# A change to a kernel

A Trainium2 kernel in raw Bass. Each change is traced through the code before it is run; then its result is given, and at the end why.

## The inputs

From the reference program:

~~~python
D_MODEL = 2048
BATCH = 1
SEQ = 256
DEPTH = 1
GRID_W = 64
CTX_LEN = 256
N_MIXERS = 2
S5_GROUP = 16
S5_GROUPS = D_MODEL // S5_GROUP
S5_STATE = 64
S5_DT_MIN = 0.001
S5_DT_MAX = 0.1
HG_HEADS = 16
HG_DK = D_MODEL // HG_HEADS
HG_DV = D_MODEL // HG_HEADS
HG_CHUNK = 32
MLP_HIDDEN = 4 * D_MODEL
NORM_EPS = 1e-6
DEPTH_2 = 2
CONV_DIM = D_MODEL // 2
CONV_GROUPS = 8
CONV_GROUP_DIM = CONV_DIM // CONV_GROUPS
CONV_WIDTH = 31
CONV_PAD = (CONV_WIDTH - 1) // 2
SGU_DIM = D_MODEL // 2
SGU_HEADS = 8
SGU_HEAD_DIM = SGU_DIM // SGU_HEADS
CHUNK = 128
IN_DIM = 2 * CONV_DIM + 2 * SGU_DIM
MIX_DIM = CONV_DIM + SGU_DIM
FNET_GROUPS = 8
FNET_GROUP_DIM = D_MODEL // FNET_GROUPS
D_FF = ((8 * D_MODEL + 3 * 256 - 1) // (3 * 256)) * 256
N_EVEN = (DEPTH_2 + 1) // 2
N_ODD = DEPTH_2 // 2
RMS_EPS = 1e-6
LN_EPS = 1e-5
_first_inputs = second_inputs
_narrow_inputs = second_inputs
_drawn_inputs = setup_inputs
def setup_inputs(seed=0):
    out = dict(first_inputs(seed))
    for name, value in second_inputs(seed + 1).items():
        if name != "x":
            out[name + "_2"] = value
    return out
def setup_inputs(seed=0):
    import zlib
    import numpy as np
    out = dict(_drawn_inputs(seed))
    spreads = {}
    factors = {}
    for name, (base, spread) in spreads.items():
        noise = np.random.default_rng([zlib.crc32(name.encode()), seed]).standard_normal(out[name].shape)
        drawn = base * np.exp(spread * noise) if base else spread * noise
        out[name] = __import__('jax').numpy.asarray(drawn.astype(out[name].dtype))
    for name, factor in factors.items():
        out[name] = (out[name] * factor).astype(out[name].dtype)
    return out
~~~

## The kernel

This version passes the check below. Parts that the changes do not touch are left out, as marked.

~~~python
from contextlib import ExitStack
import numpy as np
import concourse.bass as bass
from concourse import mybir
F32 = mybir.dt.float32
F32R = mybir.dt.float32r
I32 = mybir.dt.int32
ALU = mybir.AluOpType
ACT = mybir.ActivationFunctionType
AX = mybir.AxisListType
P = 128
D = 2048
KT = D // P
TOK = 256
# ... lines 15 to 21 left out
UK, UN = 4, 512
SLOTS = 4
NT = UN // P
HALF = TOK // 2 + 1
EPS = 1e-6
LN_EPS = 1e-5
ds = bass.ds
def dft_tables():
    n = np.arange(TOK)
    ang = 2.0 * np.pi * ((n[:, None] * n[None, :]) % TOK) / TOK
    cos, sin = np.cos(ang) / np.sqrt(TOK), np.sin(ang) / np.sqrt(TOK)
    channels = [t[dt * P:(dt + 1) * P, 0:HALF] for t in (cos, sin) for dt in range(2)]
    odd = -sin[0:P]
    odd[0] = cos[P]
    sign = -np.ones((P, 1))
# ... lines 37 to 45 stand in the diff
    sel_c = np.zeros((P, 2, P // 2), np.float32)
    for g in range(P):
        sel_g[g, g % 2, g // 2] = 1.0
    for r in range(P):
        g, h = divmod(r, GRP)
        sel_c[r, g % 2, (g // 2) * GRP + h] = 1.0
    eye = np.tile(np.eye(GRP, dtype=np.float32), (GT, 1))
    eye_c = np.tile(np.eye(NCH, dtype=np.float32), (P // NCH, 1))
    group = np.repeat(np.eye(GT, dtype=np.float32), GRP, axis=0)
    spread = np.tile(np.eye(GRP, dtype=np.float32), (GT, L))
    return np.concatenate([sel_g.reshape(P, P), sel_c.reshape(P, P), eye, eye_c, group, spread], axis=1)
# ... lines 57 to 64 left out
def two_layer_kernel(nc, a, out):
    ctx = ExitStack()
    with ctx:
        def sem(name):
            return ctx.enter_context(nc.semaphore(name))
        size_of = {F32: 4, F32R: 4, I32: 4}
        class Region:
            def __init__(self, start, end):
                self.at, self.end = start, end
            def __call__(self, name, shape, dt=F32):
                n = size_of[dt] * int(np.prod(shape[1:]))
                t = nc.alloc_sbuf_tensor_at(name, shape, dt, offset=self.at)
                self.at += (n + 31) // 32 * 32
                assert self.at <= self.end, (name, self.at - self.end)
                return t
        KB = 1024
        whole = Region((nc.sbuf_base + 63) // 64 * 64, nc.sbuf_usable_end)
# ... lines 82 to 89 stand in the diff
        work_at = whole.at
        cols, at = {}, 0
        for name, n in [("b_mod", 64), ("mix_post", 16), ("mlp_pre", 16), ("mlp_post", 16), ("s5_d", 16),
                        ("mix_g", 32), ("ffn_g", 32), ("final_g", 16), ("fnet_b", 16), ("dw_b", 8),
                        ("cln_g", 8), ("cln_b", 8), ("sln_g", 8), ("sln_b", 8), ("dw_w", 248)]:
# ... lines 95 to 97 left out
        s5 = Region(work_at, whole.end)
# ... lines 99 to 132 left out
        adarow = s5("adarow", [P, UN])
# ... lines 134 to 160 left out
        w_hi = gm("w_hi", [P, SLOTS, UK * UN], F32R)
        w_lo = gm("w_lo", [P, SLOTS, UK * UN], F32R)
# ... lines 163 to 167 left out
        tmp = gm("tmp", [P, 2, NT, TOK])
        rs = gm("rs", [P, 2, TOK])
# ... lines 170 to 177 left out
        QZ = 8 * KB
        wsr = Region(hid_at + QZ, hid_at + QZ + 4 * KB)("wsr", [P, 8, P])
        wst = Region(hid_at + QZ + 4 * KB, hid_at + 2 * QZ)("wst", [P, 8, P])
        vt = Region(hid_at + 3 * QZ, y_at)("vt", [P, 2, 8, P])
        W_CONV, PAD = 31, 15
        CONV_POOL = 2
        pad_w = TOK + 2 * PAD
        conv_in = Region(y_at, y_at + 16 * KB)("conv_in", [P, 8, pad_w])
        conv_sq = Region(y_at, y_at + QZ)("conv_sq", [P, 8, TOK])
        sgub = Region(y_at + 15 * KB, y_at + 16 * KB)("sgub", [8, P])
# ... lines 188 to 192 left out
        acc = ctx.enter_context(nc.psum_tensor("acc", [P, 8, 512], F32))
        ps = [acc[:, i, :] for i in range(8)]
# ... lines 195 to 248 left out
        REST = FF % (KT * P) // UN
# ... lines 250 to 253 left out
        w_ab_in, w_ab_out, w_fnet = wv(a["ab_w_in_2"][0]), wv(a["ab_w_out_2"][0]), wv(a["fnet_w_out_2"][0])
# ... lines 255 to 258 left out
        AB_IN = (MLP[0] + 32 * MLP_PARTS, MLP[1] + 8 * MLP_PARTS)
        AB_OUT = (AB_IN[0] + 32, AB_IN[1] + 8)
        FFN0 = (AB_OUT[0] + 16, AB_OUT[1] + 4)
        FFN_UNITS, FFN_BLOCKS = 48 * FULL + 8 * REST + 4 * REST, 12 * FULL + 2 * REST + 4
        FNET = (FFN0[0] + FFN_UNITS, FFN0[1] + FFN_BLOCKS)
        FFN1 = (FNET[0] + 16, FNET[1] + 4)
        UNITS, BLOCKS = FFN1[0] + FFN_UNITS, FFN1[1] + FFN_BLOCKS
        HID0, HID1 = 4 * MLP_PARTS, 4 * MLP_PARTS + 4 * FULL + REST
        CH = 4
# ... lines 268 to 284 stand in the diff
            def __init__(self, n, block, post, gain, shift, sq, to_xin):
                self.n, self.block, self.post, self.gain, self.shift = n, block, post, gain, shift
                self.sq, self.to_xin = sq, to_xin
                self.xn = NCK * [0, 1, 3, 5].index(n)
                self.x0 = X_SEAM.get(n)
# ... lines 290 to 300 left out
        def GEMM_SP(sp):
            def unit(u, slot, src, k, col, early=None):
                if early is not None and early < SLOTS:
                    sp.wait_ge(ada_unit, ADA_UNITS - SLOTS + early + 1)
                else:
                    sp.wait_ge(lo_ready, u - (SLOTS - 1))
                sp.dma_start(raw[:, slot, :, :], src[:, ds(k * UK, UK), ds(col, UN)]).then_inc(raw_ready[slot], 16)
            def block_(u, src, col, k0=0):
                for k in range(4):
                    unit(u + k, k, src, k0 + k, col)
            for k in range(4):
                unit(k, k, w_glu, k, 0, early=k)
            block_(4, w_glu, D)
# ... lines 314 to 317 left out
            def glu(i):
                block_(8 * i, w_glu, i * UN)
                block_(8 * i + 4, w_glu, i * UN + D)
            with sp.Fori(1, 4) as i:
                glu(i)
            with sp.Fori(0, MLP_PARTS) as q:
                with sp.Fori(0, 4) as i:
                    block_(32 * q + (4 * i + MLP[0]), w_in, q * (4 * UN) + i * UN)
                with sp.Fori(0, 4) as i:
                    block_(32 * q + (4 * i + (MLP[0] + 16)), w_out, i * UN, q * 4)
            with sp.Fori(0, 2) as i:
                block_(8 * i + AB_IN[0], w_ab_in, i * UN)
                block_(8 * i + (AB_IN[0] + 4), w_ab_in, i * UN + D // 2)
            with sp.Fori(0, 4) as i:
                block_(4 * i + (AB_IN[0] + 16), w_ab_in, i * UN + D)
            sp.wait_ge(conv_in_ready, 1)
# ... lines 334 to 341 stand in the diff
                        block_(48 * q + (8 * i + base), w_gate[l], q * (4 * UN) + i * UN)
                        block_(48 * q + (8 * i + (base + 4)), w_up[l], q * (4 * UN) + i * UN)
                    with sp.Fori(0, 4) as i:
                        block_(48 * q + (4 * i + (base + 32)), w_down[l], i * UN, q * 4)
                b2 = base + 48 * FULL
                with sp.Fori(0, REST) as i:
                    block_(8 * i + b2, w_gate[l], i * UN + FULL * 4 * UN)
                    block_(8 * i + (b2 + 4), w_up[l], i * UN + FULL * 4 * UN)
                b3 = b2 + 8 * REST
                for v in range(4 * REST):
                    unit(b3 + v, v % SLOTS, w_down[l], 4 * FULL + v % REST, v // REST * UN)
            ffn(0, FFN0[0])
            block_(FNET[0], w_fnet, 0)
            sp.wait_ge(x_rs, 3)
            sp.dma_start(dft[:, :], a["c_dft"]).then_inc(dft_in, 16)
            with sp.Fori(1, 4) as i:
                block_(4 * i + FNET[0], w_fnet, i * UN)
            ffn(1, FFN1[0])
            for t in range(4):
                dh, th = divmod(t, 2)
                sp.wait_ge(final_sb, t + 1)
                sp.dma_start(out[0, th * P:(th + 1) * P, dh * (D // 2):(dh + 1) * (D // 2)],
# ... lines 364 to 370 stand in the diff
                    pe.wait_ge(folded, blk - 1)
                for k in range(units):
                    slot = (slot0 + k) % SLOTS
                    if ready is not None:
                        ready(k)
                    pe.wait_ge(lo_ready, u + (k + 1))
# ... lines 377 to 388 stand in the diff
            def hid_from(part):
                return lambda k: pe.wait_ge(hid_ready, part + (k + 2))
            def seam(s):
                pe.wait_ge(folded, s.block - 1)
                if s.post:
                    for c in range(NCK):
                        pe.wait_ge(y_sq, NCK * s.n + c + 1)
                        for k in range(CH * c, CH * (c + 1)):
                            ins = pe.matmul(ps[0][:, 0:TOK], ones, s.sq[:, k, :], start=(k == 0), stop=(k == KT - 1))
                    ins.then_inc(y_sum, 1)
                for c in range(NCK):
                    pe.wait_ge(x_sq, NCK * s.n + c + 1)
                    for k in range(CH * c, CH * (c + 1)):
                        ins = pe.matmul(ps[1][:, 0:TOK], ones, s.sq[:, k, :], start=(k == 0), stop=(k == KT - 1))
                ins.then_inc(x_sum, 1)
            def mixer():
                pe.wait_ge(folded, AB_OUT[1])
                pe.wait_ge(sgu_in, 32)
# ... lines 407 to 444 stand in the diff
                def channels(g):
                    pe.wait_ge(f_even, g // 2 + 1)
                    if g >= 2:
                        pe.wait_ge(f1_sb, g - 1)
                    o = ps[2 * (g % 2)]
                    for dt in range(2):
                        pe.matmul(o[:, 0:HALF], hf[:, 2 * g + dt, 0:P], dft_c[:, dt, :], start=(dt == 0), stop=(dt == 1))
                    for dt in range(2):
                        pe.matmul(o[:, TOK:TOK + HALF], odd[:, 2 * g + dt, :], dft_c[:, 2 + dt, :],
                                  start=(dt == 0), stop=False, skip_group_check=True)
                    for dt in range(2):
                        ins = pe.matmul(o[0:1, TOK:TOK + HALF], hf[:, 2 * g + dt, P:P + 1], dft_c[:, dt, :],
                                        start=False, stop=(dt == 1), skip_group_check=True)
                    ins.then_inc(f1_done, 1)
                def tokens(g):
# ... lines 460 to 462 left out
                    for k in range(2):
                        o = ps[4 + g % 2][:, k * TOK:(k + 1) * TOK]
                        for t in range(2):
                            ins = pe.matmul(o, tmp[:, g % 2, t, k * P:(k + 1) * P], dft_t[:, t, :], start=(t == 0), stop=(t == 1))
# ... lines 467 to 472 left out
            def ffn(base, n, hid0):
                u0, b0 = base
                def sum_of_squares():
                    pe.wait_ge(x_red, n)
                    for part in range(2):
                        ins = pe.matmul(ps[4][:, 0:TOK], ones, conv_tmp[:, part, :], start=(part == 0), stop=(part == 1))
                    ins.then_inc(x_sum, 1)
                def gate_up(u, blk):
                    block_(u, blk, 0, hid)
                    block_(u + 4, blk + 1, 1, hid)
                def down(q):
                    with pe.Fori(0, 2) as i:
                        for j in range(2):
                            block_(48 * q + (8 * i + (u0 + 32 + 4 * j)), 12 * q + (2 * i + (b0 + 8 + j)), j, xin,
                                   hid_from(4 * q + hid0))
                block_(u0, b0, 0, hid, xin_from(X_SEAM[n]), between=sum_of_squares)
                pe.wait_ge(x_ms, n + 1)
                block_(u0 + 4, b0 + 1, 1, hid)
                with pe.Fori(1, 4) as i:
                    gate_up(8 * i + u0, 2 * i + b0)
                down(0)
                with pe.Fori(1, FULL) as q:
                    with pe.Fori(0, 4) as i:
# ... lines 496 to 498 left out
                with pe.Fori(0, REST) as i:
                    gate_up(8 * i + u1, 2 * i + b1)
                u2, b2 = u1 + 8 * REST, b1 + 2 * REST
                for c in range(4):
                    block_(u2 + REST * c, b2 + c, c % 2, xin, hid_from(hid0 + 4 * FULL), REST, REST * c % SLOTS)
            def transpose_x_rows(b):
# ... lines 505 to 507 left out
                for k in range(8):
                    for t in range(2):
                        o = ps[4 * (1 - b) + k // 2]
                        ins = pe.transpose(o[:, k % 2 * TOK + t * P:k % 2 * TOK + (t + 1) * P],
                                           x_rows[:, t, (8 * b + k) * P:(8 * b + k + 1) * P], ident)
# ... lines 513 to 516 left out
            for b in range(8):
                if b in (3, 4):
                    pe.wait_ge(x_turned, b - 2)
                block_(4 * b, b, b % 2, xin, z_from if b == 0 else None,
                       between=(lambda b=b: transpose_x_rows(b - 2)) if b in (2, 3) else None)
            seam(SEAMS[0])
            with pe.Fori(0, MLP_PARTS) as q:
                with pe.Fori(0, 2) as i:
                    for j in range(2):
                        block_(32 * q + (8 * i + (MLP[0] + 4 * j)), 8 * q + (2 * i + (MLP[1] + j)), j, xin, xin_from(X_SEAM[0]))
                with pe.Fori(0, 2) as i:
                    for j in range(2):
                        block_(32 * q + (8 * i + (MLP[0] + 16 + 4 * j)), 8 * q + (2 * i + (MLP[1] + 4 + j)), j, hid, hid_from(4 * q))
            seam(SEAMS[1])
            with pe.Fori(0, 4) as i:
# ... lines 532 to 540 stand in the diff
            with pe.Fori(0, 2) as i:
                for j in range(2):
                    block_(8 * i + (FNET[0] + 4 * j), 2 * i + (FNET[1] + j), j, xin,
                           lambda k: pe.wait_ge(f_lo, 2 * (k + 1)))
            ffn(FFN1, 4, HID1)
            seam(SEAMS[5])
            for t in range(4):
                dh, th = divmod(t, 2)
                for k in range(8):
                    pe.wait_ge(xn_ready, SEAMS[5].xn + 2 * dh + k // 4 + 1)
                    ins = pe.transpose(ps[2 * t + k // 4][:, k % 4 * P:(k % 4 + 1) * P], hf[:, 8 * dh + k, th * P:(th + 1) * P], ident)
                ins.then_inc(final_tr, 1)
        def first_high_parts(act, slots):
            for slot in slots:
                act.wait_ge(raw_ready[slot], 16 * (ADA_UNITS // SLOTS + 1))
                act.activation(w_hi[:, slot, :], raw[:, slot, :, :].rearrange("p k n -> p (k n)"), ACT.Copy).then_inc(hi_ready, 1)
        def first_low_parts(dve, slots):
            for slot in slots:
                dve.wait_ge(hi_ready, slot + 1)
                dve.tensor_tensor(w_lo[:, slot, :], raw[:, slot, :, :].rearrange("p k n -> p (k n)"),
                                  w_hi[:, slot, :].bitcast(F32), ALU.subtract).then_inc(lo_ready, 1)
        def GEMM_ACT(act):
            def split_unit(u, slot, dma, early=False):
                act.wait_ge(raw_ready[slot], dma)
                if not early:
                    act.wait_ge(pe_unit, u - (SLOTS - 1))
                act.activation(w_hi[:, slot, :], raw[:, slot, :, :].rearrange("p k n -> p (k n)"), ACT.Copy).then_inc(hi_ready, 1)
            ADA_DMA = ADA_UNITS // SLOTS
            def split(grp, early=False, slots=range(SLOTS)):
                for slot in slots:
                    split_unit(4 * grp + slot, slot, 16 * grp + 16 * (ADA_DMA + 1), early)
            def seam(s):
                if s.post:
                    for c in range(NCK):
                        act.wait_ge(*((y_added, c + 2) if s.n == 0 else (folded, s.block - NCK + c + 1)))
                        act.activation(s.sq[:, CH * c:CH * (c + 1), :], y[:, CH * c:CH * (c + 1), :], ACT.Square).then_inc(y_sq, 1)
                    act.wait_ge(y_ms, s.n + 1)
                    act.activation(rs[:, 0, :], rs[:, 0, :], ACT.Sqrt).then_inc(y_root, 1)
# ... lines 579 to 581 left out
                act.activation(rs[:, 1, :], rs[:, 1, :], ACT.Sqrt).then_inc(x_root, 1)
                if s.to_xin:
                    for c in range(NCK):
                        act.wait_ge(xn_ready, s.xn + c + 1)
                        if s.shift:
                            for k in range(CH * c, CH * (c + 1)):
# ... lines 588 to 590 left out
                        act.activation(xin[:, CH * c:CH * (c + 1), 0:TOK], hf[:, CH * c:CH * (c + 1), :], ACT.Copy).then_inc(xin_hi, 1)
            def join_raw(n, grp, blk):
                gain, k0 = RAW_GAIN[n], X_SEAM[n]
                for c in range(NCK):
                    split(grp + 1 + c)
                    act.wait_ge(folded, blk + c + 1)
                    for k in range(CH * c, CH * (c + 1)):
                        ins = act.activation(hid[:, k, 0:TOK], xr[:, k, :], ACT.Identity, scale=gain(k))
                    ins.then_inc(xin_hi, 1)
                    act.activation(y[:, CH * c:CH * (c + 1), :], xr[:, CH * c:CH * (c + 1), :], ACT.Square).then_inc(x_sq, 1)
                act.wait_ge(x_ms, n + 1)
                act.activation(rs[:, 1, :], rs[:, 1, :], ACT.Sqrt).then_inc(x_root, 1)
            def hidden(blk, chunk, half, dst):
                act.wait_ge(folded, blk + 1)
                act.activation(dst[:, ds(CH * chunk, CH) if not isinstance(chunk, int) else slice(CH * chunk, CH * (chunk + 1)), 0:TOK],
                               tmp[:, half], ACT.Copy).then_inc(hid_hi, 1)
            def square_x(s, c):
                act.wait_ge(*((x_new, NCK * s.n + c + 1) if s.post else (folded, s.block - NCK + c + 1)))
                act.activation(s.sq[:, CH * c:CH * (c + 1), :], xr[:, CH * c:CH * (c + 1), :], ACT.Square).then_inc(x_sq, 1)
            def ffn(base, s):
                g0, b0 = base[0] // 4, base[1]
                def gate_up(grp, blk, chunk):
                    split(grp + 1)
                    act.wait_ge(folded, blk + 1)
                    act.activation(tmp[:, 0], tmp[:, 0], ACT.Silu).then_inc(gate_act, 1)
# ... lines 616 to 634 left out
            def copy_x(b):
                act.wait_ge(x_rows_tr, b + 1)
                act.activation(xr[:, 8 * b:8 * b + 8, :].rearrange("p k t -> p (k t)"),
                               acc[:, 4 * (1 - b):4 * (1 - b) + 4, :].rearrange("p b n -> p (b n)"), ACT.Copy).then_inc(x_turned, 1)
            act.wait_ge(z_lo, KT)
            act.wait_ge(ada_done, 1)
            for i in range(4):
                for g in (2 * i + 1, 2 * i + 2):
# ... lines 643 to 646 left out
                    if g == 2 * i + 2:
# ... lines 648 to 650 left out
                        act.activation(tmp[:, 1], sums[1], ACT.Sigmoid).then_inc(folded, 1)
# ... lines 652 to 654 left out
            with act.Fori(0, MLP_PARTS) as q:
                with act.Fori(0, 2) as i:
                    for j in range(2):
# ... lines 658 to 660 left out
                        act.activation(tmp[:, j], sums[j], ACT.Relu).then_inc(relu_done, 1)
                        hidden(8 * q + (2 * i + (MLP[1] + j)), 2 * i + j, j, hid)
                with act.Fori(0, 4) as i:
# ... lines 664 to 666 left out
            for j in range(8):
                split(G + 1 + j)
                if j in (0, 2):
                    continue
                place, func = {1: (8, ACT.Sigmoid), 3: (12, ACT.Sigmoid)}.get(j, (4 * j, ACT.Gelu))
                act.wait_ge(pe_unit, AB_IN[0] + 4 * j + 4)
                act.wait_ge(folded, AB_IN[1] + j)
# ... lines 674 to 701 stand in the diff
            for g in range(9):
                if g < 8:
                    act.wait_ge(f1_done, g + 1)
                    if g >= 2:
                        act.wait_ge(f2_done, g - 1)
                    src, dst = ps[2 * (g % 2)], tmp[:, g % 2, 0:2, :]
                    act.activation(dst[:, :, 0:HALF], src.rearrange("p (a t) -> p a t", a=2)[:, :, 0:HALF], ACT.Copy)
                    act.activation(dst[:, 0, HALF:TOK], src[:, P - 1:0:-1], ACT.Copy)
                    act.activation(dst[:, 1, HALF:TOK], src[:, TOK + P - 1:TOK:-1], ACT.Identity, scale=dft_sign).then_inc(f1_sb, 1)
                if g:
                    act.wait_ge(f2_done, g)
                    act.activation(xin[:, 2 * g - 2:2 * g, 0:TOK], ps[4 + (g - 1) % 2].rearrange("p (k t) -> p k t", k=2), ACT.Copy).then_inc(f_hi, 1)
# ... lines 714 to 716 left out
            for t in range(4):
                act.wait_ge(final_tr, t + 1)
                act.activation(out_rows[:, t, :], acc[:, 2 * t:2 * t + 2, :].rearrange("p b n -> p (b n)"), ACT.Copy).then_inc(final_sb, 1)
        def GEMM_DVE(dve):
            MUL, ADD, SUB = ALU.mult, ALU.add, ALU.subtract
            def split(grp, slots=range(SLOTS)):
                for slot in slots:
                    dve.wait_ge(hi_ready, 4 * grp + (slot + 1))
                    dve.tensor_tensor(w_lo[:, slot, :], raw[:, slot, :, :].rearrange("p k n -> p (k n)"),
                                      w_hi[:, slot, :].bitcast(F32), SUB).then_inc(lo_ready, 1)
            def fold(units_done, half, dst):
                dve.wait_ge(pe_unit, units_done)
                dve.tensor_copy(dst, sums[half]).then_inc(folded, 1)
            def fold_into(units_done, blk, half, dst):
                dve.wait_ge(pe_unit, units_done)
                dve.wait_ge(folded, blk)
                dve.tensor_tensor(dst, dst, sums[half], ADD).then_inc(folded, 1)
            def chunk(c):
                return slice(CH * c, CH * (c + 1)) if isinstance(c, int) else ds(CH * c, CH)
            def rest(dst, src, k, done):
                return dve.tensor_tensor(dst[:, k, TOK:2 * TOK], src, dst[:, k, 0:TOK].bitcast(F32), SUB).then_inc(done, 1)
            def rsqrt(n, src, part, ms, root, done, width, eps):
                dve.tensor_scalar(rs[:, part, :], src, 1.0 / width, eps, MUL, ADD).then_inc(ms, 1)
                dve.wait_ge(root, n)
                dve.reciprocal(rs[:, part, :], rs[:, part, :]).then_inc(done, 1)
                dve.wait_ge(done, n)
            def seam(s):
                n = s.n
                if s.post:
                    dve.wait_ge(y_sum, n + 1)
                    rsqrt(n + 1, ps[0][:, 0:TOK], 0, y_ms, y_root, y_rs, D, EPS)
                    for c in range(NCK):
                        for k in range(CH * c, CH * (c + 1)):
                            ins = dve.scalar_tensor_tensor(y[:, k, :], y[:, k, :], s.post(k), rs[:, 0, :], MUL, MUL)
                        ins.then_inc(y_normed, 1)
                        dve.wait_ge(y_normed, NCK * n + c + 1)
                        dve.tensor_tensor(xr[:, chunk(c), :], xr[:, chunk(c), :], y[:, chunk(c), :], ADD).then_inc(x_new, 1)
                dve.wait_ge(x_sum, n + 1)
                rsqrt(n + 1, ps[1][:, 0:TOK], 1, x_ms, x_root, x_rs, D, EPS)
                for c in range(NCK + 1):
# ... lines 757 to 760 left out
                    if c and s.to_xin:
                        dve.wait_ge(xin_hi, s.x0 + c)
                        rest(xin, hf[:, chunk(c - 1), :], chunk(c - 1), xin_ready)
            def fourier(s):
# ... lines 765 to 767 left out
                def even_odd(c):
# ... lines 769 to 773 left out
                    dve.tensor_tensor(odd[:, chunk(c), 1:P], low, high, SUB).then_inc(f_odd, 1)
# ... lines 775 to 787 left out
            def join_raw(n, units, blk, bias):
                gain, grp = RAW_GAIN[n], units // 4
                for c in range(NCK):
                    split(grp + 1 + c, range(SLOTS if c < NCK - 1 else SLOTS - 1))
                    if bias:
                        dve.wait_ge(pe_unit, units + 4 * c + 4)
                        dve.wait_ge(folded, blk + c)
# ... lines 795 to 801 left out
                    dve.wait_ge(xin_hi, X_SEAM[n] + c + 1)
                    for k in range(CH * c, CH * (c + 1)):
                        ins = dve.scalar_tensor_tensor(hid[:, k, TOK:2 * TOK], xr[:, k, :], gain(k), hid[:, k, 0:TOK].bitcast(F32), MUL, SUB)
                    ins.then_inc(xin_ready, 1)
# ... lines 806 to 811 left out
            def ffn(base, s, hid0, gate0):
# ... lines 813 to 815 left out
                def gate_up(grp, blk, n, gate, c):
# ... lines 817 to 819 left out
                    dve.wait_ge(folded, blk)
                    dve.tensor_tensor(tmp[:, 0], sums[0], rstd, MUL).then_inc(folded, 1)
                    split(grp + 2, (0,))
                    dve.wait_ge(gate_act, gate + 1)
                    dve.tensor_tensor(tmp[:, 0], tmp[:, 0], rstd, MUL).then_inc(scaled, 1)
# ... lines 825 to 827 left out
                    dve.tensor_tensor(tmp[:, 1], sums[1], tmp[:, 0], MUL).then_inc(folded, 1)
# ... lines 829 to 856 left out
            with dve.Fori(0, 4) as i:
# ... lines 858 to 862 left out
                dve.tensor_tensor(y[:, chunk(i), :], tmp[:, 0], tmp[:, 1], MUL).then_inc(y_added, 1)
# ... lines 864 to 867 left out
            with dve.Fori(0, MLP_PARTS) as q:
                with dve.Fori(0, 2) as i:
                    for j in range(2):
# ... lines 871 to 874 left out
                        dve.scalar_tensor_tensor(tmp[:, j], sums[j], 0.0, tmp[:, j], ALU.max, MUL).then_inc(folded, 1)
                        hidden(n, 2 * i + j, j, hid)
                dve.wait_ge(y_zero, 1)
                with dve.Fori(0, 2) as i:
                    for j in range(2):
                        split(8 * q + (2 * i + (G + 5 + j)))
                        fold_into(32 * q + (8 * i + (MLP[0] + 20 + 4 * j)), 8 * q + (2 * i + (MLP[1] + 4 + j)), j, y[:, chunk(2 * i + j), :])
            seam(SEAMS[1])
            G = AB_IN[0] // 4
            def convolve(tiles, first, last):
                if first == 0:
                    for k in tiles:
                        dve.tensor_scalar(z[:, k, :], conv_in[:, k, 0:TOK], par[:, cols["dw_w"] + k:cols["dw_w"] + k + 1],
                                          par[:, cols["dw_b"] + k:cols["dw_b"] + k + 1], MUL, ADD).then_inc(conv_dve, 1)
                    first = 1
                before = (4 - CONV_POOL) * W_CONV if tiles[0] > CONV_POOL else 0
                with dve.Fori(first, last) as w:
                    for n, k in enumerate(tiles):
                        x, c = conv_in[:, k, ds(w, TOK)], par[:, ds(8 * w + (cols["dw_w"] + k), 1)]
                        dve.wait_ge(conv_dve, len(tiles) * w + (before + n + 1 - len(tiles)))
                        dve.scalar_tensor_tensor(z[:, k, :], x, c, z[:, k, :], MUL, ADD).then_inc(conv_dve, 1)
            first_half, second_half = range(CONV_POOL, 4), range(4, 8)
            for j in range(8):
# ... lines 898 to 901 left out
                if j == 2:
                    dve.wait_ge(conv_in_ready, 1)
                    dve.wait_ge(pad_zero, 1)
                    convolve(first_half, 0, 16)
                if j == 3:
                    convolve(first_half, 16, W_CONV)
                if j == 4:
                    dve.wait_ge(folded, AB_IN[1] + 4)
# ... lines 910 to 949 stand in the diff
            dve.wait_ge(f2_done, 8)
            join_raw(4, FNET[0], FNET[1], pcol("fnet_b"))
            ffn(FFN1, SEAMS[5], HID1, HID1 - HID0)
            seam(SEAMS[5])
        def GEMM_POOL(pool):
# ... lines 955 to 965 left out
            for w in range(W_CONV):
                for k in range(CONV_POOL):
                    x, c = conv_in[:, k, w:w + TOK], par[:, cols["dw_w"] + 8 * w + k:cols["dw_w"] + 8 * w + k + 1]
                    if w == 0:
                        pool.tensor_scalar(z[:, k, :], x, c, par[:, cols["dw_b"] + k:cols["dw_b"] + k + 1],
                                           ALU.mult, ALU.add).then_inc(conv_pool, 1)
                    else:
                        pool.wait_ge(conv_pool, step - 1)
                        pool.tensor_scalar(conv_tmp[:, step % 2, :], x, c, None, ALU.mult).then_inc(conv_mul, 1)
                        pool.wait_ge(conv_mul, step + 1 - CONV_POOL)
                        pool.tensor_tensor(z[:, k, :], z[:, k, :], conv_tmp[:, step % 2, :], ALU.add).then_inc(conv_pool, 1)
# ... lines 977 to 980 left out
        BLOCK_COL = {MOD[b][v]: (1 - v) * D + b * UN for b in range(4) for v in range(2)}
        BLOCK_COL.update({m: 2 * D + n * UN for n, m in enumerate(ADA)})
        def ada_units(queue, m, units=range(UK)):
            col = BLOCK_COL[m]
            for k in units:
                if m:
                    queue.wait_ge(ada_unit, 4 * m + (k - 3))
                queue.dma_start(raw[:, k, :, :], w_mod[:, k * UK:(k + 1) * UK, col:col + UN]).then_inc(raw_ready[k], 16)
        @block.sync
        def _(sp):
            sp.dma_start(consts[:, :], a["c_main"]).then_inc(const_in, 16)
# ... lines 992 to 999 left out
            def load_xs(half):
                for s in range(2):
                    sp.dma_start(xs[s * NCH:(s + 1) * NCH, :, :], xch[s][:, 4 * half:4 * half + 4, :]).then_inc(xs_in, 16)
# ... lines 1003 to 1046 left out
        def _(pe):
# ... lines 1048 to 1053 left out
            pe.transpose(ps[7][:, 0:2 * KT], crow[:, :], ident[0:2 * KT, 0:2 * KT]).then_inc(cond_tr, 1)
            def transpose_parameters():
# ... lines 1056 to 1058 left out
                pe.transpose(ps[7][:, 0:3 * KT], prows[0:3 * KT, 4, :], ident[0:3 * KT, 0:3 * KT]).then_inc(par_tr, 1)
# ... lines 1060 to 1221 left out
        def _(act):
# ... lines 1223 to 1231 left out
            act.activation(cond[:, :, 47:49], ps[7][:, 0:2 * KT].rearrange("p (q k) -> p k q", q=2), ACT.Copy).then_inc(cond_ready, 1)
# ... lines 1233 to 1250 left out
            def copy_adarow(n, m):
# ... lines 1252 to 1254 left out
                act.activation(adarow[:, :], ps[0][:, :], ACT.Copy).then_inc(ada_sb, 1)
            def square_x(half):
                act.wait_ge(xs_in, 32 * (half + 1))
                for j in range(4):
                    act.activation(xs[:, j, :], xs[:, j, :], ACT.Square, accum_out=rstd_x[:, 4 * half + j:4 * half + j + 1]).then_inc(xs_sq, 1)
# ... lines 1260 to 1264 left out
            def copy_lam_powers(n):
                if n:
                    act.wait_ge(e_sb, 4 * n)
                act.activation(ps[5][:, 256:400].rearrange("p (r b m) -> p r b m", r=2, b=CB), lp[:, :, n * CB:(n + 1) * CB, :], ACT.Copy).then_inc(lpp_sb, 1)
            def copy_r8(n):
                act.activation(r8[:, :, 1:2 * NCH], r8all[:, n * CB:(n + 1) * CB].unsqueeze(2).broadcast_to([P, CB, 2 * NCH - 1]), ACT.Copy).then_inc(r8_sb, 1)
            def copy_e(n):
                if n:
                    act.wait_ge(v_done, n)
                for q in range(4):
                    act.wait_ge(e_tr, 4 * n + (q + 1))
                    act.activation(ew[:, :, :, :].rearrange("p r b m -> p (r b m)")[:, q * 512:(q + 1) * 512],
                                   ps[3 + 2 * (q % 2)], ACT.Copy).then_inc(e_sb, 1)
            def copy_modulation(b):
                act.wait_ge(ada_col, b + 1)
                act.wait_ge(c_sel, (1, 3, 6, 8)[b])
                act.activation(mraw[:, b, :], ps[3][:, 256:272], ACT.Copy).then_inc(mod_raw, 1)
            def copy_spread(n):
                act.wait_ge(mod_tr, n + 1)
                act.wait_ge(c_sel, min(n + 2, KT))
                act.activation(modt[:, :], ps[3][:, 288:320], ACT.Copy).then_inc(mod_t, 1)
# ... lines 1286 to 1313 left out
            def copy_output(n):
                act.wait_ge(z_tr, n + 1)
                act.activation(xin[:, n:n + 1, 0:TOK].rearrange("p o (c i) -> p (o i) c", i=L),
                               ps[7][:, 256:512].rearrange("p (i c) -> p i c", i=L), ACT.Copy).then_inc(z_hi, 1)
# ... lines 1318 to 1327 left out
            act.activation(par2[:, :], ps[7][:, 0:3 * KT], ACT.Copy).then_inc(par_sb, 1)
# ... lines 1329 to 1335 left out
            act.activation(rstd_x[:, :], rstd_x[:, :], ACT.Sqrt).then_inc(rstd_root, 1)
# ... lines 1337 to 1387 left out
        def _(dve):
# ... lines 1389 to 1403 left out
            dve.tensor_copy(arow[:, 2, :].rearrange("r (s p) -> r s p", s=2),
                            ldt[:, :].unsqueeze(2).broadcast_to([P, 2, NST])).then_inc(ldt_wide, 1)
# ... lines 1406 to 1555 left out
            def modulation(c, b):
# ... lines 1557 to 1565 left out
                tt(mrhs[:, 4 * b:4 * b + 4, :].rearrange("p n (c g) -> p (n c) g", g=GT),
                   mcol[:, :, :, :].rearrange("p n a q -> p (n a q)").unsqueeze(2).broadcast_to([P, 16, GT]),
                   group.unsqueeze(1).broadcast_to([P, 16, GT]), MUL).then_inc(mod_sb, 1)
            def finish(n):
                dve.wait_ge(z_hi, n + 1)
                vw = lambda v: v.rearrange("p o (c i) -> p (o i) c", i=L)
                tt(vw(xin[:, n:n + 1, TOK:2 * TOK]), ps[7][:, 256:512].rearrange("p (i c) -> p i c", i=L),
                   vw(xin[:, n:n + 1, 0:TOK].bitcast(F32)), SUB).then_inc(z_lo, 1)
# ... lines 1574 to 1585 left out
            dve.reciprocal(rstd_x[:, :], rstd_x[:, :]).then_inc(rstd_ready, 1)
# ... lines 1587 to 1746 left out
    arrays.update(c_main=main_consts(), c_s5=s5_consts(), c_dft=dft_tables())
# ... lines 1748 to 1754 left out
~~~

## The check

Each version is built for the chip and then run in the instruction-level simulator with its race detector on. The run must end, and the outputs must be finite and agree with the reference within bounds. A version can fail by a data race, a semaphore race, a deadlock, NaN or inf, wrong values, a read of memory that it has not written, or a refusal by the build. The simulator fills memory that was never written with NaN and refuses most reads of bytes that still belong to an earlier tile.

## Change 1, to the kernel above

~~~diff
--- before.py
+++ after.py
@@ -37,9 +37,10 @@
     sign[0] = 1.0
     return np.ascontiguousarray(np.concatenate(channels + [cos[0:P], odd, sign], axis=1)).astype(np.float32)
 def main_consts():
-    c = np.zeros((P, 2 * P), np.float32)
+    c = np.zeros((P, 2 * P + 16), np.float32)
     c[:, :P] = np.eye(P)
-    c[:, P:] = 1.0
+    c[:, P:2 * P] = 1.0
+    c[:, 2 * P + 7] = 1.0
     return c
 def s5_consts():
     sel_g = np.zeros((P, 2, P // 2), np.float32)
@@ -82,8 +83,9 @@
         raw = whole("raw", [P, SLOTS, UK, UN])
         xin_at = whole.at
         xin = whole("xin", [P, KT, 2 * TOK], F32R)
-        consts = whole("consts", [P, 2 * P])
+        consts = whole("consts", [P, 2 * P + 16])
         ident, ones = consts[:, 0:P], consts[:, P:2 * P]
+        one_column = [consts[:, 2 * P + 7 - k:2 * P + 15 - k] for k in range(8)]
         par = whole("par", [P, 4 * P])
         ada = whole("ada", [P, 4 * KT])
         rstd_x = whole("rstd_x", [64, L])
@@ -268,17 +270,18 @@
         NCK = KT // CH
         X_SEAM = {0: 0, 1: NCK, 2: 3 * NCK, 4: 4 * NCK}
         X_MIX = 2 * NCK
+        MIX_ORDER = (2, 3, 0, 1)
         (hi_ready, lo_ready, pe_unit, x_turned, folded, gate_act, relu_done, hid_hi, hid_ready, y_added, y_zero, x_rows_in,
          x_rows_tr, coef_ready, xin_hi, xin_ready, y_sq, y_sum, y_ms, y_root, y_rs, y_normed, x_new, x_sq, x_sum,
          x_ms, x_root, x_rs, xn_ready, xn_shifted, pad_zero, conv_in_ready, conv_in2_ready, conv_dve,
-         conv_pool, conv_mul, conv_mean, conv_centred, conv_sqd, conv_var, conv_ms, conv_root, conv_rs, conv_normed,
+         conv_pool, conv_mul, conv_mean, conv_centred, conv_sqd, conv_var, conv_ms, conv_root, conv_rs, conv_bc, conv_normed,
          conv_out, v_mean, v_mu, v_centred, v_sqd, v_var, v_ms, v_root, v_rs, v_scaled, v_out, v_tr,
          v_sb, sgu_in, ws_tr, ws_sb, mixed, gated, dft_in, f1_done, f1_sb, f2_done, f_hi, f_lo, f_odd, f_even, final_tr, final_sb,
          x_red, scaled, out_done) = (sem(n) for n in """
             hi_ready lo_ready pe_unit x_turned folded gate_act relu_done hid_hi hid_ready y_added y_zero x_rows_in x_rows_tr
             coef_ready xin_hi xin_ready y_sq y_sum y_ms y_root y_rs y_normed x_new x_sq x_sum x_ms x_root x_rs
             xn_ready xn_shifted pad_zero conv_in_ready conv_in2_ready conv_dve conv_pool conv_mul conv_mean
-            conv_centred conv_sqd conv_var conv_ms conv_root conv_rs conv_normed conv_out v_mean v_mu
+            conv_centred conv_sqd conv_var conv_ms conv_root conv_rs conv_bc conv_normed conv_out v_mean v_mu
             v_centred v_sqd v_var v_ms v_root v_rs v_scaled v_out v_tr v_sb sgu_in ws_tr ws_sb mixed gated dft_in
             f1_done f1_sb f2_done f_hi f_lo f_odd f_even final_tr final_sb x_red scaled out_done""".split())
         class Seam:
@@ -334,8 +337,9 @@
             sp.wait_ge(conv_in2_ready, 1)
             sp.dma_start(sgub[:, :], a["sgu_b_2"][0]).then_inc(sgu_in, 16)
             sp.dma_start(wsr[:, :, :], a["sgu_w_2"][0].rearrange("h p q -> p h q")).then_inc(sgu_in, 16)
-            with sp.Fori(0, 4) as i:
-                block_(4 * i + AB_OUT[0], w_ab_out, i * UN)
+            for i in range(4):
+                for k in range(4):
+                    unit(AB_OUT[0] + 4 * i + k, k, w_ab_out, MIX_ORDER[k], i * UN)
             def ffn(l, base):
                 with sp.Fori(0, FULL) as q:
                     with sp.Fori(0, 4) as i:
@@ -364,7 +368,7 @@
                              out_rows[:, t, :]).then_inc(out_done, 16)
             sp.wait_ge(out_done, 64)
         def GEMM_PE(pe):
-            def block_(u, blk, half, operand, ready=None, units=4, slot0=0, between=None):
+            def block_(u, blk, half, operand, ready=None, units=4, slot0=0, between=None, after=1, order=None):
                 if not isinstance(blk, int):
                     pe.wait_ge(folded, blk + (-1))
                 elif blk > 1:
@@ -377,12 +381,13 @@
                     for q in range(UK):
                         for n in range(NT):
                             w = slice(q * UN + n * P, q * UN + (n + 1) * P)
-                            o, kt = ps[4 * half + n][:, 0:TOK], UK * k + q
-                            pe.matmul(o, w_hi[:, slot, w], operand[:, kt, 0:TOK], start=(kt == 0), stop=False)
+                            o, kt = ps[4 * half + n][:, 0:TOK], UK * (order[k] if order else k) + q
+                            pe.matmul(o, w_hi[:, slot, w], operand[:, kt, 0:TOK], start=(k + q == 0), stop=False)
                             pe.matmul(o, w_hi[:, slot, w], operand[:, kt, TOK:2 * TOK], start=False, stop=False)
-                            ins = pe.matmul(o, w_lo[:, slot, w], operand[:, kt, 0:TOK], start=False, stop=(kt == UK * units - 1))
+                            ins = pe.matmul(o, w_lo[:, slot, w], operand[:, kt, 0:TOK], start=False,
+                                            stop=(k == units - 1 and q == UK - 1))
                     ins.then_inc(pe_unit, 1)
-                    if between is not None and k == 1:
+                    if between is not None and k == after:
                         between()
             def xin_from(base):
                 return lambda k: pe.wait_ge(xin_ready, base + k + 1)
@@ -407,38 +412,49 @@
                 for h in range(8):
                     ins = pe.transpose(ps[5 + h // 4][:, h % 4 * P:(h % 4 + 1) * P], wsr[:, h, :], ident)
                 ins.then_inc(ws_tr, 1)
+                for k in range(8):
+                    ins = pe.matmul(ps[4][:, 0:TOK], ones, z[:, 24 + k, :], start=(k == 0), stop=(k == 7))
+                ins.then_inc(v_mean, 1)
+                pe.wait_ge(v_sqd, 1)
+                for k in range(8):
+                    ins = pe.matmul(ps[7][:, 0:TOK], ones, tmp[:, k // 4, k % 4, :], start=(k == 0), stop=(k == 7))
+                ins.then_inc(v_var, 1)
+                def mixed_to(h, n):
+                    return ps[4 + h // 2][:, h % 2 * TOK + n * P:h % 2 * TOK + (n + 1) * P]
+                pe.wait_ge(ws_sb, 1)
+                pe.wait_ge(v_ms, 1)
+                for h in range(8):
+                    for n in range(2):
+                        pe.matmul(mixed_to(h, n), ident[0:8, h:h + 1].broadcast_to([8, P]), sgub[:, :],
+                                  start=(h % 2 + n == 0), stop=False, skip_group_check=True)
+                pe.wait_ge(v_out, 1)
+                for n in range(2):
+                    for h in range(8):
+                        ins = pe.transpose(ps[2 * n + h // 4][:, h % 4 * P:(h % 4 + 1) * P], z[:, 24 + h, n * P:(n + 1) * P], ident)
+                ins.then_inc(v_tr, 1)
+                pe.wait_ge(v_sb, 1)
                 pe.wait_ge(conv_dve, (8 - CONV_POOL) * W_CONV)
                 pe.wait_ge(conv_pool, CONV_POOL * W_CONV)
                 for k in range(8):
                     ins = pe.matmul(ps[k // 2][:, k % 2 * TOK:(k % 2 + 1) * TOK], ones, z[:, k, :], start=True, stop=True)
                 ins.then_inc(conv_mean, 1)
-                for k in range(8):
-                    ins = pe.matmul(ps[4][:, 0:TOK], ones, z[:, 24 + k, :], start=(k == 0), stop=(k == 7))
-                ins.then_inc(v_mean, 1)
-                pe.wait_ge(conv_sqd, 1)
-                for k in range(8):
-                    ins = pe.matmul(ps[k // 2][:, k % 2 * TOK:(k % 2 + 1) * TOK], ones, conv_sq[:, k, :], start=True, stop=True)
-                ins.then_inc(conv_var, 1)
-                pe.wait_ge(v_sqd, 1)
-                for k in range(8):
-                    ins = pe.matmul(ps[7][:, 0:TOK], ones, tmp[:, k // 4, k % 4, :], start=(k == 0), stop=(k == 7))
-                ins.then_inc(v_var, 1)
-                pe.wait_ge(v_out, 1)
-                pe.wait_ge(conv_ms, 1)
-                for n in range(2):
-                    for h in range(8):
-                        ins = pe.transpose(ps[2 * n + h // 4][:, h % 4 * P:(h % 4 + 1) * P], z[:, 24 + h, n * P:(n + 1) * P], ident)
-                ins.then_inc(v_tr, 1)
-                pe.wait_ge(ws_sb, 1)
-                def mixed_to(h, n):
-                    return ps[4 + h // 2][:, h % 2 * TOK + n * P:h % 2 * TOK + (n + 1) * P]
-                pe.wait_ge(v_sb, 1)
                 for h in range(8):
                     for n in range(2):
-                        pe.matmul(mixed_to(h, n), ident[0:8, h:h + 1].broadcast_to([8, P]), sgub[:, :], start=True, stop=False)
-                        ins = pe.matmul(mixed_to(h, n), vt[:, n, h, :], wst[:, h, :], start=False, stop=True)
+                        ins = pe.matmul(mixed_to(h, n), vt[:, n, h, :], wst[:, h, :], start=False, stop=True, skip_group_check=True)
                     if h % 4 == 3:
                         ins.then_inc(mixed, 1)
+                pe.wait_ge(conv_sqd, 1)
+                pe.wait_ge(gated, 2)
+                for k in range(8):
+                    ins = pe.matmul(ps[7][0:8, 0:TOK], one_column[k], conv_sq[:, k, :], start=(k == 0), stop=(k == 7))
+                ins.then_inc(conv_var, 1)
+            def spread_conv_rstd():
+                pe.wait_ge(conv_rs, 1)
+                for k in range(8):
+                    ins = pe.matmul(ps[4 + k // 2][:, k % 2 * TOK:(k % 2 + 1) * TOK], ident[0:8, k:k + 1].broadcast_to([8, P]),
+                                    rs[0:8, 1, :], start=True, stop=True)
+                    if k % 4 == 3:
+                        ins.then_inc(conv_bc, 1)
             def fourier():
                 pe.wait_ge(folded, FNET[1])
                 pe.wait_ge(dft_in, 16)
@@ -532,9 +548,11 @@
                 for j in range(2):
                     block_(8 * i + (AB_IN[0] + 4 * j), 2 * i + (AB_IN[1] + j), j, xin, xin_from(X_SEAM[1]))
             mixer()
-            with pe.Fori(0, 2) as i:
-                for j in range(2):
-                    block_(8 * i + (AB_OUT[0] + 4 * j), 2 * i + (AB_OUT[1] + j), j, xin, xin_from(X_MIX))
+            for b in range(4):
+                if b == 1:
+                    pe.wait_ge(conv_normed, 2)
+                block_(AB_OUT[0] + 4 * b, AB_OUT[1] + b, b % 2, xin, xin_from(X_MIX) if b == 0 else None,
+                       between=spread_conv_rstd if b == 0 else None, after=0, order=MIX_ORDER)
             ffn(FFN0, 2, HID0)
             seam(SEAMS[3])
             fourier()
@@ -674,28 +692,27 @@
                 act.activation(z[:, place:place + 4, :], sums[j % 2], func).then_inc(folded, 1)
             act.wait_ge(ws_tr, 1)
             act.activation(wst[:, :, :], acc[:, 5:7, :].rearrange("p b (h q) -> p (b h) q", q=P), ACT.Copy).then_inc(ws_sb, 1)
-            act.wait_ge(conv_centred, 1)
-            act.activation(conv_sq[:, :, :], z[:, 0:8, :], ACT.Square).then_inc(conv_sqd, 1)
             act.wait_ge(v_centred, 1)
             act.activation(tmp[:, :, :, :].rearrange("p a b t -> p (a b) t"), z[:, 24:32, :], ACT.Square).then_inc(v_sqd, 1)
             act.wait_ge(v_ms, 1)
             act.activation(rs[:, 0, :], rs[:, 0, :], ACT.Sqrt).then_inc(v_root, 1)
-            act.wait_ge(conv_ms, 1)
-            act.activation(conv_sq[:, :, :], conv_sq[:, :, :], ACT.Sqrt).then_inc(conv_root, 1)
             act.wait_ge(v_tr, 1)
             act.activation(vt[:, :, :, :].rearrange("p n h c -> p (n h c)"), acc[:, 0:4, :].rearrange("p b n -> p (b n)"), ACT.Copy).then_inc(v_sb, 1)
-            act.wait_ge(conv_normed, 1)
+            act.wait_ge(conv_centred, 1)
+            act.activation(conv_sq[:, :, :], z[:, 0:8, :], ACT.Square).then_inc(conv_sqd, 1)
             for c in range(2):
+                act.wait_ge(gated, c + 1)
+                act.activation(xin[:, CH * (c + 2):CH * (c + 3), 0:TOK], z[:, 16 + CH * c:16 + CH * (c + 1), :], ACT.Copy).then_inc(xin_hi, 1)
+            act.wait_ge(conv_ms, 1)
+            act.activation(rs[0:8, 1, :], rs[0:8, 1, :], ACT.Sqrt).then_inc(conv_root, 1)
+            for c in range(2):
+                act.wait_ge(conv_normed, c + 1)
                 for k in range(CH * c, CH * (c + 1)):
                     ins = act.activation(z[:, k, :], z[:, k, :], ACT.Silu, bias=par[:, cols["cln_b"] + k:cols["cln_b"] + k + 1],
                                          scale=par[:, cols["cln_g"] + k:cols["cln_g"] + k + 1])
                 ins.then_inc(conv_out, 1)
-            for c in range(2):
                 act.wait_ge(conv_out, c + 1)
                 act.activation(xin[:, CH * c:CH * (c + 1), 0:TOK], z[:, CH * c:CH * (c + 1), :], ACT.Copy).then_inc(xin_hi, 1)
-            for c in range(2):
-                act.wait_ge(gated, c + 1)
-                act.activation(xin[:, CH * (c + 2):CH * (c + 3), 0:TOK], z[:, 16 + CH * c:16 + CH * (c + 1), :], ACT.Copy).then_inc(xin_hi, 1)
             join_raw(2, AB_OUT[0] // 4, AB_OUT[1])
             ffn(FFN0, SEAMS[3])
             seam(SEAMS[3])
@@ -910,40 +927,50 @@
                     dve.tensor_tensor(conv_in[:, 4:8, PAD:PAD + TOK], z[:, 4:8, :], z[:, 12:16, :], MUL).then_inc(conv_in2_ready, 1)
                     dve.wait_ge(conv_in2_ready, 1)
                 if j >= 4:
-                    convolve(second_half, 7 * (j - 4), min(7 * (j - 3), 26))
-            convolve(second_half, 26, W_CONV)
+                    convolve(second_half, 7 * (j - 4), min(7 * (j - 3), 24))
             zc, zu, zv = z[:, 0:8, :], z[:, 16:24, :], z[:, 24:32, :]
             flat = "p k t -> p (k t)"
             lower = acc[:, 0:4, :].rearrange("p b n -> p (b n)")
             def wide(v):
                 return v.unsqueeze(1).broadcast_to([P, 8, TOK])
-            dve.wait_ge(conv_mean, 1)
-            dve.scalar_tensor_tensor(zc.rearrange(flat), lower, -1.0 / P, zc.rearrange(flat), MUL, ADD).then_inc(conv_centred, 1)
             dve.wait_ge(v_mean, 1)
             dve.tensor_scalar(rs[:, 1, :], ps[4][:, 0:TOK], 1.0 / (8 * P), None, MUL).then_inc(v_mu, 1)
             dve.wait_ge(v_mu, 1)
             dve.tensor_tensor(zv, zv, wide(rs[:, 1, :]), SUB).then_inc(v_centred, 1)
-            dve.wait_ge(conv_var, 1)
-            dve.tensor_scalar(conv_sq[:, :, :].rearrange(flat), lower, 1.0 / P, LN_EPS, MUL, ADD).then_inc(conv_ms, 1)
+            convolve(second_half, 24, 27)
             dve.wait_ge(v_var, 1)
-            rsqrt(1, ps[7][:, 0:TOK], 0, v_ms, v_root, v_rs, 8 * P, LN_EPS)
+            dve.tensor_scalar(rs[:, 0, :], ps[7][:, 0:TOK], 1.0 / (8 * P), LN_EPS, MUL, ADD).then_inc(v_ms, 1)
+            convolve(second_half, 27, 28)
+            dve.wait_ge(v_root, 1)
+            dve.reciprocal(rs[:, 0, :], rs[:, 0, :]).then_inc(v_rs, 1)
+            dve.wait_ge(v_rs, 1)
             dve.tensor_tensor(zv, zv, wide(rs[:, 0, :]), MUL).then_inc(v_scaled, 1)
             dve.wait_ge(v_scaled, 1)
             for k in range(8):
                 ins = dve.tensor_scalar(z[:, 24 + k, :], z[:, 24 + k, :], par[:, cols["sln_g"] + k:cols["sln_g"] + k + 1],
                                         par[:, cols["sln_b"] + k:cols["sln_b"] + k + 1], MUL, ADD)
             ins.then_inc(v_out, 1)
-            dve.wait_ge(conv_root, 1)
-            dve.reciprocal(conv_sq[:, :, :], conv_sq[:, :, :]).then_inc(conv_rs, 1)
-            dve.wait_ge(conv_rs, 1)
-            dve.tensor_tensor(zc, zc, conv_sq[:, :, :], MUL).then_inc(conv_normed, 1)
+            convolve(second_half, 28, W_CONV)
+            dve.wait_ge(conv_mean, 1)
+            dve.scalar_tensor_tensor(zc.rearrange(flat), lower, -1.0 / P, zc.rearrange(flat), MUL, ADD).then_inc(conv_centred, 1)
             for c in range(2):
                 dve.wait_ge(mixed, c + 1)
                 dve.tensor_tensor(z[:, 16 + CH * c:16 + CH * (c + 1), :].rearrange(flat), z[:, 16 + CH * c:16 + CH * (c + 1), :].rearrange(flat),
                                   acc[:, 4 + 2 * c:6 + 2 * c, :].rearrange("p b n -> p (b n)"), MUL).then_inc(gated, 1)
-            for c in range(4):
+            for c in range(2):
                 dve.wait_ge(xin_hi, X_MIX + c + 1)
-                rest(xin, z[:, CH * c:CH * (c + 1), :] if c < 2 else z[:, 8 + CH * c:8 + CH * (c + 1), :], chunk(c), xin_ready)
+                rest(xin, z[:, 16 + CH * c:16 + CH * (c + 1), :], chunk(2 + c), xin_ready)
+            dve.wait_ge(conv_var, 1)
+            dve.tensor_scalar(rs[0:8, 1, :], ps[7][0:8, 0:TOK], 1.0 / P, LN_EPS, MUL, ADD).then_inc(conv_ms, 1)
+            dve.wait_ge(conv_root, 1)
+            dve.reciprocal(rs[0:8, 1, :], rs[0:8, 1, :]).then_inc(conv_rs, 1)
+            for c in range(2):
+                dve.wait_ge(conv_bc, c + 1)
+                dve.tensor_tensor(z[:, CH * c:CH * (c + 1), :].rearrange(flat), z[:, CH * c:CH * (c + 1), :].rearrange(flat),
+                                  acc[:, 4 + 2 * c:6 + 2 * c, :].rearrange("p b n -> p (b n)"), MUL).then_inc(conv_normed, 1)
+            for c in range(2):
+                dve.wait_ge(xin_hi, X_MIX + c + 3)
+                rest(xin, z[:, CH * c:CH * (c + 1), :], chunk(c), xin_ready)
             join_raw(2, AB_OUT[0], AB_OUT[1], None)
             ffn(FFN0, SEAMS[3], HID0, 0)
             fourier(SEAMS[3])
~~~

### Trace

1. Hunks in order.
- `main_consts`: 272 columns, ones in P..2P-1 and in column 2P+7.
- `consts`: 64 bytes per partition wider; `one_column[k]` is an 8-column window.
- New `MIX_ORDER` and semaphore `conv_bc`.
- SP: the AB_OUT weight loads are unrolled, with k blocks in order 2,3,0,1.
- PE `block_`: `after`, `order`, new start/stop terms.
- PE `mixer`: v statistics, bias matmuls and transposes precede conv_mean; conv_var shrinks to `ps[7][0:8, 0:TOK]`; new `spread_conv_rstd` writes banks 4-7.
- PE AB_OUT: unrolled, with the spread inside block 0.
- ACT: reordered; Sqrt on `rs[0:8, 1, :]`; gated chunks go to xin first.
- DVE: convolution cut at 24, 27, 28; conv rstd from eight rows; multiply from banks 4-7.

2. Constants. `one_column[0]` is columns 263..270, with its one at position 0; `one_column[7]` is 256..263, with its one at position 7. Window k therefore puts the partition sum of `conv_sq[:, k, :]` in row k and zero in the other seven. The highest column is 270 of 272. Accumulating eight of them with `start=(k == 0)` gives eight rows of sums. The DMA copies all of `c_main`; the dram declaration is in unseen lines, which probably follow the array. Growth is 64 bytes and the total cannot be formed. The `conv_bc` name sits between conv_rs and conv_normed in both lists, so no name shifts; the semaphore total is not shown.

3. Does the new start term alter other callers? Previously kt==0 held only at k=0, q=0; now k+q==0 says the same. Stop was kt==4*units-1, and is now k==units-1 with q==3. They are equal without an order. With MIX_ORDER the first kt is 8, yet start fires there, and the last is kt=7 with stop. Default `after=1` keeps the old `between` position.

4. Weight order. SP loads unit AB_OUT[0]+4i+k into slot k from rows of block MIX_ORDER[k]; PE multiplies slot k by `operand` block order[k]. Both use 2,3,0,1 in all four column blocks. `unit` still waits lo_ready ≥ u-3.

5. Convolution ranges. j=4..7 give 0-7, 7-14, 14-21, 21-24; then 24-27, 27-28, 28-31. All 31 taps occur once. At w=24, n=0 the wait is 4*24+62+1-4=155. Tiles 2,3 gave 62, and taps 0..23 of four tiles gave 96, so the count on entry is 158. The needed earlier write (tap 23, tile 4) is number 155. The final count of 186 matches PE's `(8 - CONV_POOL) * W_CONV`. Only `first == 0` initialises.

6. v statistics. PE enters after folded AB_OUT[1], so z 24..31 is complete. v_mean goes to bank 4, beside transposes in 5 and 6; ACT reads 5-6 and DVE reads 4. DVE writes rs[:,1], waits v_mu, centres, and ACT squares into tmp after v_centred. v_var goes to bank 7. DVE makes v_ms, runs tap 27, waits v_root, takes the reciprocal, waits v_rs, scales, waits v_scaled, and applies gain and bias to reach v_out. Each dependent pair has a wait.

7. Is anything now overwritten while Pool still convolves? Formerly v_sqd, rs[:,1] and vt were written after the conv_pool wait, through PE order; now they may be written before it. Pool reads conv_in (y_at, 8*286*4 = 9152 bytes) and par, and uses `conv_tmp` and z 0,1. tmp and rs come from separate `gm` calls, and vt lies in hid_at+24 KB up to y_at, outside conv_in. The placement of `conv_tmp` is left out. It is read as a matmul operand in `ffn` while `hid` is also an operand, which argues against sharing with `hid`; sharing with tmp is not excluded by printed lines. This stays a residual risk. conv_sq does lie over conv_in, but ACT writes it after conv_centred, which follows conv_mean, and PE issued that only after conv_dve 186 and conv_pool 62.

8. Bias matmuls into banks 4-7. Old contents: banks 5,6 were read by ACT (`ws_sb` wait); 4 and 7 were read by DVE before v_ms (`v_ms` wait). For bank 4, h=0,n=0 has start=True and clears the bits of the whole bank over four quadrants. Then (0,1), (1,0), (1,1) have start=False and land on cleared bits. The Trainium skill's PSUM page says such a write overwrites and sets the bit, so each is a clean bias. The second loop adds vt·wst with start=False on set bits. Does anything clear them between? The v transposes target `ps[2 * n + h // 4]`, banks 0-3, and conv_mean targets `ps[k // 2]`, also 0-3. No bank 4-7 start intervenes. sgub at y_at+15 KB is outside conv_in and conv_sq, and sgu_in 32 was awaited.

9. Banks 0-3. Transposes are written after v_out; ACT reads them before v_sb; PE waits v_sb before conv_mean. DVE reads `lower` for conv_centred. AB_OUT block 0 overwrites banks 0-3 after xin_ready X_MIX+1, which DVE raises after conv_centred. PE also waited conv_sqd, which depends on conv_centred.

10. Gating. mixed 1 covers banks 4,5 and mixed 2 covers 6,7, so DVE reads 4-5 while PE writes 6-7: different banks. PE waits `gated` 2 before conv_var into bank 7. DVE reads `ps[7][0:8]` after conv_var, and ACT roots rs[0:8,1] after conv_ms. Of the eight conv rows every byte is written. All operands start at partition 0.

11. Spread. PE waits conv_rs 1; output k is row k of rs broadcast to 128 partitions, in bank 4+k//2. DVE's read of bank 7 precedes conv_ms, hence conv_rs. Two single-matmul starts in one bank clear bits only, so the first half's data stay. conv_bc 1 covers banks 4,5 (k 0..3) and 2 covers 6,7. The `conv_normed` 2 wait before b=1 protects banks 4-7 from block 1. Block 0's open groups are in banks 0-3 and keep their bits.

12. Could this cycle? Block 0 k=0 needs lo_ready for the first AB_OUT unit, supplied by the j=7 split before the mixer, and xin_ready X_MIX+1. DVE gives X_MIX+1 and +2 after xin_hi +1,+2, which ACT raises after gated 1,2. Then conv_var (already issued by PE), conv_ms, conv_root, conv_rs. PE spreads after k=0, DVE normalises, ACT applies Silu, waits conv_out, copies, raises xin_hi +3,+4, DVE raises xin_ready +3,+4, and PE k=2,3 proceed. No wait points backward. DVE waits v_mean before tap 24, while PE needs no conv tap until after v_sb: open.

13. Data placement. xin chunks 2,3 come from z 16..23, low parts from `chunk(2 + c)`; chunks 0,1 from z 0..7. xin_ready +1 means chunk 2, matching order[0]=2. DVE's reread of zc in conv_normed follows conv_centred through conv_sqd, conv_var and conv_rs. join_raw later writes hid and y after folded, past every read of vt, wst and conv_sq.

14. Weighing. No printed line yields a fault. The riskiest new access is the split bias accumulation in banks 4-7, closed by `start=(h % 2 + n == 0)` with the waits on ws_sb and v_ms. The remaining doubt is the unseen placement of conv_tmp, the SBUF total and the semaphore total. A pass is expected.

Verdict before the run: it passes the check (chance of passing: 87 in 100).

### Result

The version passed the check. It also gave the right result on a Trainium2 chip.

## Why change 1 passed

A near version failed with a data race:

~~~text
PsumBankConflict: PSUM bank conflict (core 0): DVE READ(acc) and the earlier PE WRITE(acc) both use PSUM bank 0, partitions 0-31, and nothing orders them: the earlier instruction is PE instruction #12020 and engine DVE is only synchronized with PE instructions through #12005.
Prior Instruction I-7606 :  PE Matmult out=[dt.float32@acc_set:[[4096, 128], [1, 256]]] in=[dt.float32r@xin_50_set+4608:[[8192, 128], [1, 256]], dt.float32r@w_lo_126_set+512:[[8192, 128], [1, 128]]] start_tensor_calc=False stop_tensor_calc=False tile_size=(128, 128) tile_position=(0, 0) 
[cut]
~~~

From that version to this one:

~~~diff
--- before.py
+++ after.py
@@ -427,5 +427,5 @@
                     for n in range(2):
                         pe.matmul(mixed_to(h, n), ident[0:8, h:h + 1].broadcast_to([8, P]), sgub[:, :],
-                                  start=True, stop=False, skip_group_check=True)
+                                  start=(h % 2 + n == 0), stop=False, skip_group_check=True)
                 pe.wait_ge(v_out, 1)
                 for n in range(2):
@@ -445,10 +445,10 @@
                         ins.then_inc(mixed, 1)
                 pe.wait_ge(conv_sqd, 1)
+                pe.wait_ge(gated, 2)
                 for k in range(8):
-                    ins = pe.matmul(ps[0][0:8, TOK:2 * TOK], one_column[k], conv_sq[:, k, :], start=(k == 0), stop=(k == 7))
+                    ins = pe.matmul(ps[7][0:8, 0:TOK], one_column[k], conv_sq[:, k, :], start=(k == 0), stop=(k == 7))
                 ins.then_inc(conv_var, 1)
             def spread_conv_rstd():
                 pe.wait_ge(conv_rs, 1)
-                pe.wait_ge(gated, 2)
                 for k in range(8):
                     ins = pe.matmul(ps[4 + k // 2][:, k % 2 * TOK:(k % 2 + 1) * TOK], ident[0:8, k:k + 1].broadcast_to([8, P]),
@@ -962,5 +962,5 @@
                 rest(xin, z[:, 16 + CH * c:16 + CH * (c + 1), :], chunk(2 + c), xin_ready)
             dve.wait_ge(conv_var, 1)
-            dve.tensor_scalar(rs[0:8, 1, :], ps[0][0:8, TOK:2 * TOK], 1.0 / P, LN_EPS, MUL, ADD).then_inc(conv_ms, 1)
+            dve.tensor_scalar(rs[0:8, 1, :], ps[7][0:8, 0:TOK], 1.0 / P, LN_EPS, MUL, ADD).then_inc(conv_ms, 1)
             dve.wait_ge(conv_root, 1)
             dve.reciprocal(rs[0:8, 1, :], rs[0:8, 1, :]).then_inc(conv_rs, 1)
~~~

The tightest place is the eight-row conv variance, because output block 0 starts before it is used. DVE raises `xin_ready` for the gated chunks before its `conv_var` wait. That lets PE begin `block_(AB_OUT[0] + 4 * b, ...)` in banks 0-3 while DVE has still to read the variance. The passing code keeps that read apart with `ps[7][0:8, 0:TOK]`. `pe.wait_ge(gated, 2)` first frees bank 7 of the mixed result, and PE next writes it in `spread_conv_rstd`, after `conv_rs`.

The near version put the variance in `ps[0][0:8, TOK:2 * TOK]`. Its message shows a PE write of 256 columns from `xin` at +4608 with `w_lo` at +512: kt = 4608/512 = 9, so k=0 (order 2), q=1, n=0, which is bank 0. PE #12020 follows #12005, the last PE instruction that DVE is synchronized with. The printed part of the message does not name the DVE instruction. The gap of 15 fits the matmuls of block 0 up to the named one: 12 for q=0 and 3 for q=1, n=0. That would make #12005 the last `conv_var` matmul, which DVE awaits just before the `conv_ms` `tensor_scalar`, the only printed DVE read of bank 0 after that wait in the mixer.

The diff also mends a second fault, which the message does not report. With `start=True` on every bias matmul, each start cleared the bits of its whole bank, so the later `vt` matmuls would have overwritten three of the four biases in each bank instead of adding to them.

In the reported conflict the columns are disjoint, but the rule, from the message and the PSUM skill page, is bank × quadrant: a different address in the same bank and 32 partitions still collides.

The trace in hindsight. The forecast was right. Step 8 rightly cleared the bias start flags, and steps 9 to 11 covered the banks of the reported conflict: block 0 stays in banks 0-3, while the variance sits in bank 7 until `conv_rs`. Step 10 gave the `gated` wait but did not spell out that block 0 runs beside the DVE read. Recounted: the wait of 155, 158 on entry, 9152 bytes, columns 256 to 270. Step 7 left the place of `conv_tmp` open, and steps 2 and 14 the SBUF and semaphore totals; the build and simulator pass settle these for the checker, and the chip run gave the right result. Step 12 rested partly on left-out DVE split lines.

To carry over. When a matmul block is started early beside an unfinished reduction, list the PSUM banks the block writes and check that every later DVE or ACT read of a small result that nothing orders against the block's writes lies in another bank, since disjoint columns of one bank and quadrant still collide.
